# A change to a kernel

A Trainium2 kernel in raw Bass. Each change is traced through the code before it is run; then its result is given, and at the end why.

## The inputs

From the reference program:

~~~python
D_MODEL = 1024
BATCH = 1
SEQ = 512
DEPTH = 2
N_A = DEPTH // 2
N_B = DEPTH - N_A
HEAD_DIM = 64
MEM_LEN = 256
N_MEM_HEADS = 4
MEM_WIDTH = N_MEM_HEADS * HEAD_DIM
MIX_WIDTH = D_MODEL - MEM_WIDTH
CONV_CH = MIX_WIDTH
CONV_WIDTH = 31
N_FOX_HEADS = MIX_WIDTH // HEAD_DIM
D_FF = 2816
FFN_CONV_WIDTH = 3
BLOCK_Q = 128
RMS_EPS = 1e-6
LN_EPS = 1e-5
GRID_W = 64
CHUNK = 128
Q_BLOCK = 128
D_A = D_MODEL // 2
H_A = 8
HD_A = D_A // H_A
D_B = D_MODEL // 2
H_B = D_B // HEAD_DIM
KV_HEADS = 2
Q_PER_KV = H_B // KV_HEADS
D_KV = KV_HEADS * HEAD_DIM
ROPE_AXIS_DIM = HEAD_DIM // 2
ROPE_THETA = 10000.0
EPS = 1e-6
SPLITS = (D_A, D_A, D_A, D_B, D_KV, D_KV, D_B)
D_IN = sum(SPLITS)
D_MIX = D_A + D_B
_drawn_inputs = setup_inputs
def setup_inputs(seed=0):
    out = dict(first_inputs(seed))
    for name, value in second_inputs(seed + 1).items():
        if name != "x":
            out[name + "_2"] = value
    return out
def setup_inputs(seed=0):
    import zlib
    import numpy as np
    out = dict(_drawn_inputs(seed))
    spreads = {}
    factors = {'ln_b': 2.724, 'g_mem': 6.029, 'ln_a_b_2': 3.948, 'q_norm_g_2': 8.0, 'k_norm_g_2': 8.0}
    for name, (base, spread) in spreads.items():
        noise = np.random.default_rng([zlib.crc32(name.encode()), seed]).standard_normal(out[name].shape)
        drawn = base * np.exp(spread * noise) if base else spread * noise
        out[name] = __import__('jax').numpy.asarray(drawn.astype(out[name].dtype))
    for name, factor in factors.items():
        out[name] = (out[name] * factor).astype(out[name].dtype)
    return out
~~~

## The kernel

This version passes the check below. Parts that the changes do not touch are left out, as marked.

~~~python
from contextlib import ExitStack
import concourse.bass as bass
from concourse import mybir
P = 128
T = 512
TM = 256
D = 1024
KT = D // P
HD = 64
MIX = 768
MT = MIX // P
CW = 31
Q = 32
NQ = P // Q
# ... lines 15 to 18 left out
DFF = 2816
FT = DFF // P
QT = T // P
UNIT = KT * P
SLOTS = 4
LINE = 256
AHEAD = SLOTS - 1
N_FOX = 12
N_MEM = 4
N_GQA = 8
DA = 512
AT = DA // P
# ... lines 31 to 36 left out
DOWN_UNITS = DOWN_PER_TILE * KT
# ... lines 38 to 45 left out
QM_UNIT, Q_UNIT, F_UNIT = 0, 2, 2 + MT
K_UNIT = (9, 10, 12, 14, 16, 18)
V_UNIT = (11, 13, 15, 17, 19, 20)
B_UNITS = F_UNIT + 1 + 2 * MT
# ... lines 50 to 52 left out
U_IN2 = U_DN1 + DOWN_UNITS
IN2_UNITS = DFF // P
ATT_FIRST = 9
# ... lines 56 to 60 left out
L2_UNITS = IN2_UNITS + KT
UNITS = U_IN2 + 2 * L2_UNITS
def accs_before(u):
    n = u
    for first in (U_DN0, U_DN1):
        inside = min(max(u - first, 0), DOWN_UNITS)
        n -= inside - inside // DOWN_PER_TILE
    return n
PARAMS = {}
def _place_params():
    at = 0
# ... lines 72 to 86 left out
        self.sem, self.engine, self.n, self.at = sem, engine, 0, 0
# ... lines 88 to 96 left out
def two_blocks(nc, wstream, xT, memT, params, consts, rope, wsT, sbT, post_rows, out):
# ... lines 98 to 102 left out
    MUL, ADD, SUB = ALU.mult, ALU.add, ALU.subtract
    ctx = ExitStack()
    with ctx:
        start = (nc.sbuf_base + 31) // 32 * 32
        cursor = [start]
        def put(name, shape, dt, at=None):
            size = 4 if dt != bf16 else 2
            for n in shape[1:]:
                size *= n
            size = (size + 31) // 32 * 32
            where = cursor[0] if at is None else at
            if at is None:
                cursor[0] += size
            return nc.alloc_sbuf_tensor_at(name, shape, dt, offset=where)
        x = put("x", [P, KT, T], f32)
        xs_at = cursor[0]
        xs_hi = put("xs_hi", [P, KT, T], f32r)
        xs_lo = put("xs_lo", [P, KT, T], f32r)
        raw = [put(f"raw{s}", [P, UNIT], f32) for s in range(SLOTS)]
        w_hi = [put(f"w_hi{s}", [P, KT, P], f32r) for s in range(SLOTS)]
        w_lo = [put(f"w_lo{s}", [P, KT, P], f32r) for s in range(SLOTS)]
        fs_at = cursor[0]
# ... lines 125 to 129 left out
        prob = [put(f"prob{i}", [P, 2, T], f32, fs_at + i * 2 * T * 4) for i in range(2)]
# ... lines 131 to 133 left out
        rstd = put("rstd", [P, T], f32)
# ... lines 135 to 143 left out
        head_r = put("head_r", [P, 40], f32)
        nraw = put("nraw", [P, 2], f32)
        nmax = put("nmax", [P, 4], f32)
        rsum = put("rsum", [P, 4], f32)
        rinv = put("rinv", [P, 4], f32)
# ... lines 149 to 160 left out
        def region():
            at = [h0]
# ... lines 163 to 179 left out
        take = region()
        hid_hi = take("hid_hi", [P, FT, T], f32r)
        hid_lo = take("hid_lo", [P, FT, T], f32r)
        take = region()
# ... lines 184 to 203 left out
        take = region()
# ... lines 205 to 209 left out
        vm1 = take("vm1", [P, 2, TM])
        pt1 = [[take(f"pt1_{n}_{i}", [P, QT, T]) for i in range(2)] for n in range(2)]
# ... lines 212 to 227 stand in the diff
        sb_sb = take("sb_sb", [P, AT, P])
        k_lo = put("k_lo", [P, 2, T], f32r, take.at())
# ... lines 230 to 236 stand in the diff
        two_banks = [banks[:, 2 * i:2 * i + 2, :] for i in range(4)]
        bank = [two_banks[i // 2][:, i % 2, :] for i in range(8)]
        acc = bank[0:2]
        b_stat, b_cast = bank[2], bank[3]
        b_s = [bank[0], bank[1], bank[4], bank[5]]
        b_vt = [bank[6], bank[7]]
        b_mix = bank[7]
        b_turn = [bank[7], bank[6]]
# ... lines 245 to 250 stand in the diff
        TURNED_LAST = QT - 1 + KT - HEAD_BANKS + 1
        LAST_BANKS = (bank[2], bank[3], bank[5], bank[6], bank[7])
# ... lines 253 to 264 left out
        def sem(name):
            return ctx.enter_context(nc.semaphore(name))
# ... lines 267 to 277 left out
        unit_in = [sem(f"unit_in{s}") for s in range(SLOTS)]
        unit_hi = sem("unit_hi")
        unit_lo = sem("unit_lo")
        unit_used = sem("unit_used")
        acc_free = sem("acc_free")
        consts_b = sem("consts_b")
        g_in_ok = sem("g_in_ok")
        split_hi = sem("split_hi")
# ... lines 286 to 310 left out
        vt_down = sem("vt_down")
        at_s = sem("at_s")
        at_max = sem("at_max")
        at_exp = sem("at_exp")
        at_inv = sem("at_inv")
        at_p = sem("at_p")
        at_t = sem("at_t")
# ... lines 318 to 323 stand in the diff
        tap0 = sem("tap0")
        taps = sem("taps")
# ... lines 326 to 343 left out
        yb_ok = sem("yb_ok")
# ... lines 345 to 356 left out
        def attention(name, heads, causal, q_of, k_of, v_of, pt, keys, gates, tile0, read, banks=tight):
# ... lines 358 to 370 left out
        def half(h):
            return slice(HD * (h % 2), HD * (h % 2) + HD)
        def mem_attention(name, qm, kv, vm, pt, read, banks=tight):
# ... lines 374 to 378 left out
        (SP_A, SP_YA, SP_F0, SP_Q, SP_KV, SP_YF, SP_F1, SP_C0, SP_YC0, SP_C1, SP_C1_LAST, SP_YC1) = range(12)
        XF_A, XF_O0, XF_Q, XF_KV, XF_O1, XF_C = range(6)
        att_m0 = mem_attention("m0", qm0, mem_kv0, vm0, [pt0], lambda p: (o_down, p + 1), spaced)
        att_m1 = mem_attention("m1", qm1, mem_kv1, vm1, pt1, lambda p: (o_down, 2 + p + 1), spaced)
        att_f = attention(
            "fox", N_FOX, True,
            lambda h, qt: qf[half(h), h // 2, qt * P:(qt + 1) * P],
            lambda h, nk: kf[half(h), h // 2, 0:nk],
            lambda h, kt: vf[:, kt, h * HD:(h + 1) * HD], pt1, T, gates, 0,
            lambda p: (o_down, 4 + p + 1) if p < MT - 2 else (split_lo, KT * SP_YF + 2 + p + 1), spaced)
        att_g = [attention(
# ... lines 390 to 397 stand in the diff
        def keys_of(a, qt):
            return (qt + 1) * P if a.causal else a.keys
# ... lines 400 to 405 stand in the diff
        def b_pair(i):
            p = (i - B_LATE) // QT
            if i < B_LATE or (i - B_LATE) % QT:
                return None
            return (att_m1, p) if p < 2 else (att_f, p - 2)
        def a_steps(j, k):
            return [i for i, at in enumerate(A_AT) if at == (j, k)]
        def b_steps(j, k):
            return [i for i, at in enumerate(B_AT) if at == (j, k)]
        def pair_ended(s):
            return (s - 5) // QT if s >= 5 and (s - 5) % QT == 0 else None
# ... lines 417 to 438 left out
        VT_M0, VT_M1, VT_F, VT_C0, VT_C1, VT_END = 0, 2, 4, 4 + MT, 5 + MT, 6 + MT
        block = ctx.enter_context(nc.Block())
        @block.sync
        def _(sp):
            def weights(u):
                if u >= SLOTS:
                    sp.wait_ge(unit_lo, u - SLOTS + 1)
                sp.dma_start(raw[u % SLOTS][:], wstream[u]).then_inc(unit_in[u % SLOTS], 16)
            def x_tiles(i):
                sp.dma_start(x[:, 2 * i:2 * i + 2, :], xT[:, 2 * i:2 * i + 2, :]).then_inc(x_in[i], 16)
            weights(0)
            sp.dma_start(par[:, 0:FIRST_PARAMS], params[:, 0:FIRST_PARAMS]).then_inc(gains_in, 16)
            for i in range(4):
                sp.dma_start(memx[:, 2 * i:2 * i + 2, :], memT[:, 2 * i:2 * i + 2, :]).then_inc(mem_in[i], 16)
            weights(1)
            weights(2)
            x_tiles(0)
            weights(3)
            x_tiles(1)
            weights(4)
            x_tiles(2)
            x_tiles(3)
            sp.dma_start(par[:, FIRST_PARAMS:], params[:, FIRST_PARAMS:]).then_inc(params_in, 16)
# ... lines 462 to 475 stand in the diff
                    sp.dma_start(out[:, q, c], o_sb(2 * q + c)).then_inc(out_done, 16)
            sp.wait_ge(out_done, 16 * KT)
        @block.gpsimd
        def _(pool):
            def low(s, u):
                pool.wait_ge(unit_hi, u + 1)
                nc.gpsimd.tensor_tensor(w_lo[s][:].rearrange("p k c -> p (k c)"), raw[s][:],
                                        w_hi[s][:].rearrange("p k c -> p (k c)").bitcast(f32),
                                        SUB).then_inc(unit_lo, 1)
            def scale_block(a, i):
                nk = keys_of(a, i % QT)
                b = a.i0 + i
# ... lines 488 to 495 stand in the diff
            def lows(first, end):
                n = (end - first) // SLOTS
# ... lines 498 to 512 left out
            pool.wait_ge(unit_lo, 3)
            low(3, 3)
            low(0, 4)
            pool.wait_ge(unit_lo, 6)
# ... lines 517 to 537 left out
            for l in range(2):
                u0 = U_IN2 + l * L2_UNITS
# ... lines 540 to 546 left out
        def _(act):
# ... lines 548 to 555 left out
            def high_for(step):
                u = step + AHEAD
                if u < UNITS:
                    high(u)
            def split(no, gain, source, ready=None):
                for k in range(KT):
                    if ready is not None:
                        ready(k)
                    kw = {} if gain is None else {"scale": col(gain, k)}
# ... lines 565 to 576 left out
            def residual(first, name, no, gain, change):
                for m in range(KT):
                    if first + m != U_OUT0 and m < KT - 1:
                        high_for(first + m)
                    if m == KT - 1:
                        for k in range(KT - 1):
                            tile_free(change, first + m, k)
                            A(xs_hi[:, k, :], x[:, k, :], ACT.Copy, scale=col(gain, k)).then_inc(split_hi, 1)
                    act.wait_ge(acc_free, accs_before(first + m) + 1)
                    square(name, m, x[:, m, :])
                A(xs_hi[:, KT - 1, :], x[:, KT - 1, :], ACT.Copy, scale=col(gain, KT - 1)).then_inc(split_hi, 1)
                act.wait_ge(split_lo, KT * (no + 1))
                high_for(first + KT - 1)
            def attend(a, hook):
                pairs = a.heads // 2
                for i in range(a.n + 5):
                    if 2 <= i <= a.n + 1:
                        odd_down(a, i - 2)
                    if i < a.n:
                        exponentials(a, i)
                    if i >= 8 and i % QT == 0 and i // QT - 2 < pairs:
                        hook(i // QT - 2)
            def exponentials(a, i):
# ... lines 600 to 612 stand in the diff
                act.wait_ge(at_t, 2 * (a.i0 + i) + 2)
                if qt == 0 and a.p0 + p:
                    act.wait_ge(at_o, 2 * (a.p0 + p + 1 - len(a.pts)))
                A(pt_of(a, p)[1][:, 0:nt, qt * P:(qt + 1) * P], a.t[1][:, 0:nt * P].rearrange("p (k q) -> p k q", q=P),
                  ACT.Copy).then_inc(at_pt_odd, 1)
            def out_high(a):
                def hook(p):
                    act.wait_ge(at_o, 2 * (a.p0 + p) + 2)
                    A(xs_hi[:, a.tile0 + p, :], a.o[(a.p0 + p) % len(a.o)][:], ACT.Copy).then_inc(split_hi, 1)
                return hook
            def values_down(no, dst, src_bank):
                act.wait_ge(vt_up, no + 1)
                A(dst, src_bank, ACT.Copy).then_inc(vt_down, 1)
            def ffn(l, up, dn, name):
# ... lines 627 to 629 left out
                with act.Fori(0, FT // 2) as g:
                    for j in range(2):
# ... lines 632 to 636 left out
                        for e, (src, dst) in enumerate(((u_g, t_g), (u_v, t_v))):
# ... lines 638 to 641 left out
                            A(dst[:], src[:, 2:T + 2], ACT.Identity, scale=par[:, bass.ds(ch * 3 + (w0 + 2), 1)],
                              bias=par[:, bass.ds(ch + b0, 1)]).then_inc(tap0, 1)
# ... lines 644 to 798 left out
            for l in range(2):
# ... lines 800 to 804 left out
                if l == 1:
                    squares_of_x(2)
                    for k in range(KT):
# ... lines 808 to 810 left out
                        A(xs_hi[:, k, HEAD:T], turned_last(k), ACT.Copy,
                          scale=col("pre_g1", k)).then_inc(split_hi, 1)
# ... lines 813 to 818 left out
                def token_norm():
                    for t in range(AT):
# ... lines 821 to 824 left out
                        A(va[:, t, :], va[:, t, :], ACT.Identity, scale=col(f"lna_g{l}", t),
                          bias=col(f"lna_b{l}", t)).then_inc(s_act, 1)
# ... lines 827 to 846 left out
                def squares_of_o(c, q):
# ... lines 848 to 854 left out
                    A((sq_qk, va_tok)[c][:, q, :], (b_first, b_second)[c][q][:], ACT.Square,
                      accum_out=ss[:, n:n + 1]).then_inc(ss_ok, 1)
                def squares_of_x(q):
                    act.wait_ge(x_new, x_parts(0, q, 1))
                    unread = (va[:, 0:2, :], va[:, 2:4, :], ga[:, 0:2, :], ua[:, 0:2, :])[q]
                    A(unread.rearrange("p a t -> p (a t)").rearrange("p (k t) -> p k t", t=P),
                      x[:, :, q * P:(q + 1) * P], ACT.Square, accum_out=x_ss[:, q:q + 1]).then_inc(x_ss_ok, 1)
                for j in range(3, IN2_UNITS):
# ... lines 863 to 876 left out
                    for n, (_, i) in enumerate(steps_in(j)):
# ... lines 878 to 881 left out
                        if l == 0 and j == 9 and n == 1:
                            x_turned(5)
# ... lines 884 to 891 stand in the diff
                        tokens(2)
                    if j == 11:
                        centred_square(2)
                        centred_square(3)
                    act.wait_ge(acc_free, a0 + j)
                    for t in range(3) if j == 3 else (j - 1,) if j <= 5 else ():
                        A(sq_qk[:, t, :], qk[:, t, :], ACT.Square).then_inc(q_sq, 1)
                        A(qk[:, t, :], qk[:, t, :], ACT.Copy,
                          scale=col(f"qn{l}" if t < 4 else f"kn{l}")).then_inc(q_gain, 1)
# ... lines 901 to 908 left out
                    if j in (12, 16):
                        for t in (0, 1) if j == 12 else (2, 3):
                            A(gb[:, t, :], gb[:, t, :], ACT.Silu).then_inc(gb_silu, 1)
                    if j >= 20:
                        for t in (0, 1) if j == 20 else (2,):
                            A(ga[:, t % 2, :], ga[:, t % 2, :], ACT.Silu).then_inc(ga_silu, 1)
                def released(k):
                    if k < KT - 1:
# ... lines 917 to 934 stand in the diff
                for q in range(QT):
                    squares_of_o(0, q)
# ... lines 937 to 941 left out
                high_for(u0 + IN2_UNITS + QT + 1)
# ... lines 943 to 947 left out
                if l == 0:
                    for k in range(KT):
                        act.wait_ge(turned, QT - 1 + max(k - HEAD_BANKS + 1, 0))
                        A(xs_hi[:, k, 0:HEAD], turned_head(k), ACT.Copy,
                          scale=col("pre_g1", k)).then_inc(split_hi, 1)
# ... lines 953 to 955 left out
        def _(dve):
            V = nc.vector
            own = Tally(dve_did, dve)
            def take_acc(u, a):
                dve.wait_ge(unit_used, u + 1)
                return acc[a % 2]
            def scaled(dst, u, width=T, by=None, factor=None, bank=None):
                src = take_acc(u, accs_before(u))
                if bank is not None:
                    src = bank
                by = rstd if by is None else by
                p = dst.shape[0]
                if factor is None:
                    V.tensor_tensor(dst, src[0:p, 0:width], by[0:p, 0:width], MUL).then_inc(acc_free, 1)
                else:
                    V.scalar_tensor_tensor(out=dst, in0=src[0:p, 0:width], scalar=factor, in1=by[0:p, 0:width],
                                           op0=MUL, op1=MUL).then_inc(acc_free, 1)
            def split(no, gain, source, ready=None):
                for k in range(KT):
                    dve.wait_ge(split_hi, KT * no + k + 1)
                    kw = 1.0 if gain is None else col(gain, k)
                    V.scalar_tensor_tensor(out=xs_lo[:, k, :], in0=source(k), scalar=kw,
                                           in1=xs_hi[:, k, :].bitcast(f32), op0=MUL, op1=SUB).then_inc(split_lo, 1)
            def add_square(name, k):
                base = norm_at[name][1]
                dve.wait_ge(squared, base + k + 1)
                src = (sq_va if name in ("ln0", "ln1") else sq)[(base + k) % 2][:]
# ... lines 983 to 1085 left out
            def even_down(a, i):
                p, qt = i // QT, i % QT
                nt = keys_of(a, qt) // P
                dve.wait_ge(at_t, 2 * (a.i0 + i) + 1)
                if qt == 0 and a.p0 + p:
                    dve.wait_ge(at_o, 2 * (a.p0 + p + 1 - len(a.pts)))
                V.tensor_copy(pt_of(a, p)[0][:, 0:nt, qt * P:(qt + 1) * P],
                              a.t[0][:, 0:nt * P].rearrange("p (k q) -> p k q", q=P)).then_inc(at_pt_even, 1)
# ... lines 1094 to 1297 left out
            def y_low(k):
                dve.wait_ge(split_hi, KT * SP_YF + k + 1)
                src = qm1[:, k, :] if k < 2 else qf[:, k - 2, :] if k < KT - 2 else att_f.o[0][:]
                V.tensor_tensor(xs_lo[:, k, :], src, xs_hi[:, k, :].bitcast(f32), SUB).then_inc(split_lo, 1)
# ... lines 1302 to 1352 left out
            for l in range(2):
                u0 = U_IN2 + l * L2_UNITS
                a0 = accs_before(u0)
                entry = "fin" if l == 0 else "pre1"
                invert(entry)
                spread(entry, rstd)
# ... lines 1359 to 1364 stand in the diff
                        dve.wait_ge(rope_ok, nth)
                    dve.wait_ge(q_gain, nth + 1)
                    own.link(V.stream_shuffle(roped[:], qk[:, t, :], HALF_TURN))
                    own.did(V.tensor_tensor(roped[:], roped[:], rope_sb[:, 1, :], MUL))
                    own.link(V.tensor_tensor(qk[:, t, :], qk[:, t, :], rope_sb[:, 0, :], MUL))
                    V.tensor_tensor(qk[:, t, :], qk[:, t, :], roped[:], ADD).then_inc(rope_ok, 1)
# ... lines 1371 to 1374 left out
                def q_low(p):
                    dve.wait_ge(qk_hi, 12 * l + (2 if p == 0 else 6 + 2 * p))
                    for e in range(2):
                        V.tensor_tensor(q_stack[p % 2][e][half(1 - e), :], qk[half(e), p, :],
                                        q_stack[p % 2][e][half(e), :].bitcast(f32), SUB).then_inc(qk_lo, 1)
# ... lines 1380 to 1385 left out
                def va_sum(t):
                    dve.wait_ge(acc_free, a0 + 6 + t + 1)
# ... lines 1388 to 1392 left out
                    if t == AT - 1:
# ... lines 1394 to 1396 left out
                def centred(t):
                    if t == 0:
# ... lines 1399 to 1406 stand in the diff
                    dve.wait_ge(z_up, AT * l + t + 1)
                    z = b_mix[:].rearrange("p (c i) -> p c i", i=P)
                    own.link(V.tensor_tensor(z, z, sb_sb[:, t:t + 1, :].to_broadcast([P, QT, P]), ADD))
                    V.tensor_tensor(ua[:, t, :], b_mix[:], ua[:, t, :], MUL).then_inc(z_down, 1)
                def ya(t):
                    dve.wait_ge(ga_silu, AT * l + t + 1)
                    dve.wait_ge(z_down, AT * l + t + 1)
                    V.tensor_tensor(ua[:, t, :], ua[:, t, :], ga[:, t % 2, :], MUL).then_inc(ya_ok, 1)
                def y_low(k, source):
                    dve.wait_ge(split_hi, KT * no + k + 1)
                    V.tensor_tensor(xs_lo[:, k, :], source, xs_hi[:, k, :].bitcast(f32), SUB).then_inc(split_lo, 1)
                for j in range(IN2_UNITS):
# ... lines 1419 to 1426 left out
                    for n, (_, i) in enumerate(steps_in(j)):
                        if j == 18 and n == 1:
# ... lines 1429 to 1454 stand in the diff
                        rope(1)
                        rope(2)
# ... lines 1457 to 1467 stand in the diff
                    if j == 10:
                        for t in (0, 1):
# ... lines 1470 to 1475 left out
                    if j == 14:
                        dve.wait_ge(cast_up, cast_no[f"ln{l}"] + 1)
                        for t in range(AT):
                            V.tensor_tensor(va[:, t, :], va[:, t, :], cast_bank(f"ln{l}")[:],
                                            MUL).then_inc(s_norm if t < AT - 1 else cast_down, 1)
                    if j >= 20:
                        ya(j - 20)
# ... lines 1483 to 1494 stand in the diff
                                           in1=g_post[:, c, :], op0=MUL, op1=MUL).then_inc(acc_free, 1)
                def row_root(q):
# ... lines 1497 to 1515 left out
                def entry_low(k, no, columns, src):
                    dve.wait_ge(split_hi, KT * no + k + 1)
                    V.scalar_tensor_tensor(out=xs_lo[:, k, columns], in0=src, scalar=col("pre_g1", k),
                                           in1=xs_hi[:, k, columns].bitcast(f32), op0=MUL, op1=SUB).then_inc(split_lo, 1)
# ... lines 1520 to 1532 left out
        def _(pe):
            MM = nc.tensor.matmul
# ... lines 1535 to 1538 left out
            def unit(u, a, hi=xs_hi, lo=xs_lo, width=T, first=None, hook=None, g=0, first_sem=None, lead=0,
                     before=(), freed=None, wait_acc=True,
# ... lines 1541 to 1557 left out
            def two_units(u, a, first, before=()):
                for e in range(2):
                    pe.wait_ge(unit_lo, u + e + 1)
                for k in range(KT):
# ... lines 1562 to 1565 left out
                    for e in range(2):
                        if k == 0:
                            pe.wait_ge(acc_free, a - 1 + e)
# ... lines 1569 to 1582 left out
                last.then_inc(turned, 1)
            def turn_rest(k):
                pe.wait_ge(split_lo, KT * SP_C1 + k - HEAD_BANKS + 1)
# ... lines 1586 to 1593 stand in the diff
                    pe.wait_ge(split_lo, first + k + 1)
                    for q in range(QT):
                        last = token_products(b_first[q][:], slot, k % 2, k, q, k == 0, k == KT - 1)
                    if k % 2 == 1:
                        last.then_inc(unit_used, 1)
                for q in range(QT):
                    for k in range(KT):
                        slot = (u + QT + k // 2) % SLOTS
                        if q == 0 and k % 2 == 0:
                            pe.wait_ge(unit_lo, u + QT + k // 2 + 1)
                        if l == 0 and q == QT - 1 and k == 0:
                            pe.wait_ge(acc_free, a + QT + 2)
                            pe.wait_ge(ss_ok, QT + 2)
                            turn(0)
                        if l == 0 and q == QT - 1 and k == 6:
                            turn(1)
                        last = token_products(b_second[q][:], slot, k % 2, k, q, k == 0, k == KT - 1)
                        if q < QT - 1 and k == KT - 1:
                            last.then_inc(o_ready, 1)
                        if q == QT - 1 and k % 2 == 1:
                            last.then_inc(unit_used, 1)
# ... lines 1615 to 1702 left out
            def transposes(a, i):
                b = a.i0 + i
                for e in range(2):
                    pe.wait_ge(at_p, 2 * b + e + 1)
                    if b:
                        pe.wait_ge(at_pt_odd if e else at_pt_even, b)
                    for k in range(keys_of(a, i % QT) // P):
                        last = nc.tensor.transpose(a.t[e][:, k * P:(k + 1) * P],
                                                   prob[b % 2][:, e, k * P:(k + 1) * P], ident)
                    last.then_inc(at_t, 1)
            def output(a, p):
                n = a.p0 + p
                pe.wait_ge(at_pt_even, a.i0 + QT * (p + 1))
                pe.wait_ge(at_pt_odd, a.i0 + QT * (p + 1))
                n1 = n - len(a.o)
                if n1 >= 0:
                    b = [c for c in attentions if c.p0 <= n1][-1]
                    s, v = b.read(n1 - b.p0)
                    pe.wait_ge(s, v)
                nt = a.keys // P
                for k in range(nt):
                    q0 = k * P if a.causal else 0
                    for e in range(2):
                        last = MM(a.o[n % len(a.o)][half(e), q0:T], a.v_of(2 * p + e, k), pt_of(a, p)[e][:, k, q0:T],
                                  start=(k == 0), stop=(k == nt - 1))
                        if k == nt - 1:
                            last.then_inc(at_o, 1)
# ... lines 1730 to 1930 left out
            for j in range(B_UNITS):
# ... lines 1932 to 1934 left out
                unit(U_B + j, accs_before(U_B) + j,
                     first=KT * SP_Q if j == 0 else KT * SP_KV if j == F_UNIT else None,
                     hook={3: lambda: stat("b")} if j == 0 else {3: lambda: cast("b")} if j == 1 else None,
                     before=before, freed=xs_free if j in (F_UNIT - 1, B_UNITS - 1) else None)
# ... lines 1939 to 1946 left out
            for l in range(2):
                u0 = U_IN2 + l * L2_UNITS
                a0 = accs_before(u0)
# ... lines 1950 to 1963 left out
                HEADS_AT = {
# ... lines 1965 to 1984 left out
                def total_va():
                    pe.wait_ge(xt_down, KT)
                    pe.wait_ge(s_sum, 1 + l)
                    MM(b_mix[:], ones, sum_va[:], start=True, stop=True).then_inc(sum_up, 1)
                def to_tokens(c):
                    if c == 0:
                        pe.wait_ge(s_act, AT * (l + 1))
# ... lines 1992 to 1996 left out
                def spatial(t):
# ... lines 1998 to 2000 left out
                    else:
                        pe.wait_ge(z_down, AT * l + t)
                    for c in range(QT):
                        for h in range(2):
                            last = MM(b_mix[HD * h:HD * (h + 1), c * P:(c + 1) * P],
# ... lines 2006 to 2023 stand in the diff
                    enter_second(u0, a0)
                for j in range(3, IN2_UNITS):
                    before = [(k, lambda i=i: attention_step(i)) for k, i in steps_in(j)] + HEADS_AT.get(j, [])
                    if l == 0 and j in (8, 9):
                        before += [(1 + 2 * i, lambda k=4 * (j - 8) + i: x_turn(k)) for i in range(4)]
                    if j == 10:
                        before.append((5, total_va))
# ... lines 2031 to 2038 left out
                    if j == 18:
                        before.append((4, lambda: spatial(0)))
                    if j == 19:
                        before.append((3, lambda: spatial(2)))
                    unit(u0 + j, a0 + j, before=before, freed=xs_free if j == IN2_UNITS - 1 else None)
                    if j == 17:
                        to_tokens(3)
                    if j == 18:
# ... lines 2047 to 2053 stand in the diff
    pad = -rows % (KT * P)
    w = np.concatenate([w, np.zeros((pad, cols), w.dtype)]) if pad else w
    w = w.reshape(-1, KT, P, cols // P, P)
    return np.ascontiguousarray(w.transpose(3, 0, 2, 1, 4)).reshape(-1, P, UNIT)
def _pairs(w, first, second):
    import numpy as np
    a, b = _tiles(w[:, first]), _tiles(w[:, second])
    return np.stack([a, b], 1).reshape(-1, P, UNIT)
def _heads_by_pair(n_groups_first):
    return [c for t in range(4) for h in (t, t + 4) for c in range(h * HD, (h + 1) * HD)]
def _stream(a):
# ... lines 2065 to 2068 left out
    order = _heads_by_pair(4)
# ... lines 2070 to 2073 left out
    for l in range(2):
        if l == 1:
# ... lines 2076 to 2078 left out
            parts += [kv[[K_UNIT.index(j) if j in K_UNIT else MT + V_UNIT.index(j)
                          for j in range(F_UNIT + 1, B_UNITS)]]]
            parts += [_tiles(np.concatenate([out[MIX:], out[:MIX]]))]
        up = a["w_up"][l]
        parts += [_pairs(up, slice(0, DFF), slice(DFF, 2 * DFF)), _tiles(a["w_down"][l])]
    for l in range(2):
        w = a["w_in_2"][l]
# ... lines 2086 to 2092 stand in the diff
    import numpy as np
    cols = np.zeros((P, N_PARAMS), np.float32)
    def put(name, v):
        v = np.asarray(v)
        if v.ndim == 1:
            v = v[:, None]
        n = v.shape[0] // P
        v = v.reshape(n, P, -1).transpose(1, 0, 2).reshape(P, -1)
        cols[:, PARAMS[name]:PARAMS[name] + v.shape[1]] = v
# ... lines 2102 to 2122 left out
def _consts():
# ... lines 2124 to 2133 left out
    c[:, 3 * P + 2 + N_FOX:] = np.tile(np.eye(Q), (NQ, 1))
# ... lines 2135 to 2167 left out
~~~

## The check

Each version is built for the chip and then run in the instruction-level simulator with its race detector on. The run must end, and the outputs must be finite and agree with the reference within bounds. A version can fail by a data race, a semaphore race, a deadlock, NaN or inf, wrong values, a read of memory that it has not written, or a refusal by the build. The simulator fills memory that was never written with NaN and refuses most reads of bytes that still belong to an earlier tile.

## Change 1, to the kernel above

~~~diff
--- before.py
+++ after.py
@@ -212,16 +212,20 @@
         fl = [take(f"fl{i}", [P, T]) for i in range(4)]
         gates = take("gates", [P, T], f32r)
         take = region()
-        q_stack = [[put("q_stack10", [P, T], f32r, take.at())]]
+        qk_at = take.at()
+        q_stack = [[put("q_stack10", [P, T], f32r, qk_at)]]
         qk = take("qk", [P, 5, T])
         vch = take("vch", [P, T])
         vtok = take("vtok", [P, QT, P])
         va = take("va", [P, AT, T])
+        ua_at = take.at()
         ua = take("ua", [P, AT, T])
         q_stack.insert(0, [put(f"q_stack0{e}", [P, T], f32r, take.at() + e * T * 4) for e in range(2)])
         ga = take("ga", [P, 2, T])
         gb = take("gb", [P, AT, T])
+        tok_at = take.at()
         va_tok = take("va_tok", [P, QT, DA])
+        sq_at = take.at()
         sq_qk = take("sq_qk", [P, 5, T])
         sum_va, rstd_va, sq_va = sq_qk[:, 0, :], sq_qk[:, 1, :], [sq_qk[:, 2, :], sq_qk[:, 3, :]]
         ws_sb = take("ws_sb", [P, N_GQA, P])
@@ -230,7 +234,19 @@
         rope_sb = take("rope_sb", [P, 2, T])
         q_stack[1].append(put("q_stack11", [P, T], f32r, take.at()))
         roped = take("roped", [P, T])
+        pt_at = take.at()
         pt2 = [take(f"pt2_{i}", [P, QT, T]) for i in range(2)]
+        prob_c = [put(f"prob_c{i}", [P, QT, QT, P], f32, at) for i, at in enumerate((fs_at, ua_at, sq_at))]
+        pt_c = put("pt_c", [P, QT, QT, P], f32, pt_at)
+        swap_c = [put(f"swap_c{i}", [P, 2, QT, P], f32, at)
+                  for i, at in enumerate((pt_at + QT * T * 4, pt_at + 6 * T * 4, tok_at + 2 * T * 4, qk_at + 2 * T * 4,
+                                          qk_at + 4 * T * 4))]
+        def probs_of(batch):
+            return prob_c[0] if batch % 2 == 0 else prob_c[1] if batch == 1 else prob_c[2]
+        def swapped(batch, half):
+            if batch % 2 == 0:
+                return swap_c[half]
+            return swap_c[4] if half else swap_c[2] if batch < 5 else swap_c[3]
         def o_sb(m):
             return pt2[m // QT][:, m % QT, :]
         banks = ctx.enter_context(nc.psum_tensor("banks", [P, 8, T], f32))
@@ -245,6 +261,7 @@
         b_key = bank[5]
         tight = ([two_banks[0], two_banks[2]], bank[6:8], bank[2:4])
         spaced = ([two_banks[1]], bank[4:6], bank[6:7])
+        paired = ([two_banks[1], two_banks[2]], (), bank[6:7])
         b_part, b_fold = bank[4:8], bank[3]
         HEAD = (QT - 1) * P
         HEAD_BANKS = 6
@@ -318,6 +335,8 @@
         at_pt_even = sem("at_pt_even")
         at_pt_odd = sem("at_pt_odd")
         at_o = sem("at_o")
+        swap_in = [sem(f"swap_in{i}") for i in range(2)]
+        turned_p = sem("turned_p")
         f_act = sem("f_act")
         f_done = sem("f_done")
         tap_mid = sem("tap_mid")
@@ -390,8 +409,8 @@
             f"gqa{l}", N_GQA, False,
             lambda h, qt: qk[half(h), h // 2, qt * P:(qt + 1) * P],
             lambda h, nk: qk[half(h), 4, 0:nk],
-            lambda h, kt: vtok[:, kt, HD * (h % 2):HD * (h % 2) + HD], [pt2], T, None, AT,
-            lambda p, l=l: (yb_ok, AT * l + p + 1), spaced) for l in range(2)]
+            lambda h, kt: vtok[:, kt, HD * (h % 2):HD * (h % 2) + HD], [], T, None, AT,
+            lambda p, l=l: (yb_ok, AT * l + p + 1), paired) for l in range(2)]
         for a in att_g:
             a.scale_rows = True
             a.stacked = True
@@ -400,6 +419,16 @@
         def steps_in(j):
             first = KT * (j - ATT_FIRST)
             return [(STEP * s - first, s) for s in range(att_g[0].n + 2) if 0 <= STEP * s - first < KT]
+        def outputs_before(l):
+            return 2 * att_g[0].p0 + 2 * (att_g[0].n // 2) * l
+        def batch_turned(s):
+            return s // 2 - 2 if s % 2 == 0 and s >= 4 else None
+        def batch_weighed(s):
+            return (s - 5) // 2 if s % 2 == 1 and s >= 5 else None
+        def swaps(l, batch):
+            return 16 * QT * QT * ((att_g[0].n // 2 * l + batch) // 2 + 1)
+        def batches(l, batch):
+            return (att_g[0].n // 2) * l + batch + 1
         def b_block(i):
             return (att_m1, i) if i < att_m1.n else (att_f, i - att_m1.n)
         B_BLOCKS = att_m1.n + att_f.n
@@ -462,14 +491,29 @@
             sp.dma_start(cst[:], consts).then_inc(consts_in, 16)
             for u in range(SLOTS + 1, 2 * SLOTS):
                 weights(u)
-            groups = UNITS // SLOTS
+            groups = (U_IN2 + ATT_FIRST + 2 * SLOTS - 1) // SLOTS
             with sp.Fori(2, groups) as g:
                 for s in range(SLOTS):
                     sp.wait_ge(unit_lo, g * SLOTS + s - SLOTS + 1)
                     sp.dma_start(raw[s][:], wstream[g * SLOTS + s]).then_inc(unit_in[s], 16)
-            for u in range(groups * SLOTS, UNITS):
-                sp.wait_ge(unit_lo, u - SLOTS + 1)
-                sp.dma_start(raw[u % SLOTS][:], wstream[u]).then_inc(unit_in[u % SLOTS], 16)
+            def exchange(l, batch):
+                sp.wait_ge(at_p, 2 * (att_g[l].i0 + 2 * batch + 2))
+                if batches(l, batch) > 2:
+                    sp.wait_ge(turned_p, 2 * (batches(l, batch) - 2))
+                for c in range(QT):
+                    for a in range(QT):
+                        sp.dma_start(swapped(batch, a // 2)[Q * c:Q * c + Q, a % 2, :, :],
+                                     probs_of(batch)[Q * a:Q * a + Q, c, :, :]).then_inc(swap_in[batch % 2], 16)
+            loaded = groups * SLOTS
+            for l in range(2):
+                for batch in range(att_g[l].n // 2):
+                    ahead = U_IN2 + l * L2_UNITS + ATT_FIRST + 2 * SLOTS - 1 + (3 * batch + 1) // 2
+                    for u in range(loaded, min(ahead, UNITS)):
+                        weights(u)
+                    loaded = max(loaded, min(ahead, UNITS))
+                    exchange(l, batch)
+            for u in range(loaded, UNITS):
+                weights(u)
             for q in range(QT):
                 for c in range(2):
                     sp.wait_ge(x_new, x_parts(1, q, c))
@@ -488,8 +532,8 @@
                 pool.wait_ge(at_inv, b + 1)
                 for e in range(2):
                     n = 2 * (b % 2) + e
-                    nc.gpsimd.tensor_scalar(prob[b % 2][:, e, 0:nk], prob[b % 2][:, e, 0:nk], rinv[:, n:n + 1],
-                                            1.0, MUL, MUL).then_inc(at_p, 1)
+                    p = probs_of(i // 2)[:, :, 2 * (i % 2) + e, :] if a.stacked else prob[b % 2][:, e, 0:nk]
+                    nc.gpsimd.tensor_scalar(p, p, rinv[:, n:n + 1], 1.0, MUL, MUL).then_inc(at_p, 1)
             def scale_probs(a):
                 for i in range(a.n):
                     scale_block(a, i)
@@ -600,13 +644,24 @@
                 nk = keys_of(a, i % QT)
                 b = a.i0 + i
                 act.wait_ge(at_max, b + 1)
+                if a.stacked:
+                    l = att_g.index(a)
+                    if i % 2 == 0 and batches(l, i // 2) > 2:
+                        act.wait_ge(swap_in[i // 2 % 2], swaps(l, i // 2) - 16 * QT * QT)
+                    if b >= 2:
+                        act.wait_ge(at_inv, b - 1)
+                    for e in range(2):
+                        n = 2 * (b % 2) + e
+                        A(probs_of(i // 2)[:, :, 2 * (i % 2) + e, :],
+                          a.s[b % len(a.s)][:, e, :].rearrange("p (c k) -> p c k", k=P), ACT.Exp, bias=nmax[:, n:n + 1],
+                          scale=head_r[:, 2 * i + e:2 * i + e + 1], accum_out=rsum[:, n:n + 1]).then_inc(at_exp, 1)
+                    return
                 if b >= 2:
                     act.wait_ge(at_t, 2 * (b - 1))
                 for e in range(2):
                     n = 2 * (b % 2) + e
-                    kw = {"scale": head_r[:, 2 * i + e:2 * i + e + 1]} if a.scale_rows else {}
                     A(prob[b % 2][:, e, 0:nk], a.s[b % len(a.s)][:, e, 0:nk], ACT.Exp, bias=nmax[:, n:n + 1],
-                      accum_out=rsum[:, n:n + 1], **kw).then_inc(at_exp, 1)
+                      accum_out=rsum[:, n:n + 1]).then_inc(at_exp, 1)
             def odd_down(a, i):
                 p, qt = i // QT, i % QT
                 nt = keys_of(a, qt) // P
@@ -884,8 +939,6 @@
                             x_turned(6)
                         if i < a.n:
                             exponentials(a, i)
-                        if 1 <= i <= a.n:
-                            odd_down(a, i - 1)
                     if l == 0 and j == 9:
                         x_turned(7)
                     if j == 17:
@@ -917,18 +970,23 @@
                         act.wait_ge(xs_free, (KT - 1) * (XF_C + l) + k + 1)
                     else:
                         act.wait_ge(unit_used, u0 + IN2_UNITS)
-                for p in range(AT):
+                def attended_high(p, k):
                     act.wait_ge(yb_ok, AT * l + p + 1)
-                    released(p)
-                    A(xs_hi[:, p, :], gb[:, p, :], ACT.Copy).then_inc(split_hi, 1)
+                    released(k)
+                    A(xs_hi[:, k, :], gb[:, p, :], ACT.Copy).then_inc(split_hi, 1)
+                for p in range(AT - 1):
+                    attended_high(p, p)
                 for t in range(AT):
                     if t == AT - 1:
+                        high_for(u0 + IN2_UNITS)
                         act.wait_ge(acc_free, a0 + IN2_UNITS)
                         A(ga[:, t % 2, :], ga[:, t % 2, :], ACT.Silu).then_inc(ga_silu, 1)
                     act.wait_ge(ya_ok, AT * l + t + 1)
-                    released(AT + t)
-                    A(xs_hi[:, AT + t, :], ua[:, t, :], ACT.Copy).then_inc(split_hi, 1)
-                for n in range(QT):
+                    released(AT - 1 + t)
+                    A(xs_hi[:, AT - 1 + t, :], ua[:, t, :], ACT.Copy).then_inc(split_hi, 1)
+                high_for(u0 + IN2_UNITS + 1)
+                attended_high(AT - 1, KT - 1)
+                for n in range(2, QT):
                     high_for(u0 + IN2_UNITS + n)
                 act.wait_ge(unit_used, u0 + IN2_UNITS + QT)
                 high_for(u0 + IN2_UNITS + QT)
@@ -1359,6 +1417,12 @@
                 dve.wait_ge(l2_in, 48 * (l + 1))
                 a = att_g[l]
                 no = (SP_YC0, SP_YC1)[l]
+                o0 = outputs_before(l)
+                def values_scaled(u):
+                    src = take_acc(u, accs_before(u))
+                    V.tensor_tensor(vch[:].rearrange("p (t c j) -> p c t j", t=QT, j=Q),
+                                    src[:].rearrange("p (c t j) -> p c t j", c=QT, j=Q),
+                                    rstd[:].rearrange("p (c t j) -> p c t j", c=QT, j=Q), MUL).then_inc(acc_free, 1)
                 def rope(t):
                     nth = 5 * l + t
                     if nth:
@@ -1399,8 +1463,15 @@
                         dve.wait_ge(sum_up, 1 + l + 1)
                     V.scalar_tensor_tensor(out=va[:, t, :], in0=b_mix[:], scalar=-1.0 / DA, in1=va[:, t, :],
                                            op0=MUL, op1=ADD).then_inc(s_cent, 1)
+                def turned_probs(batch):
+                    dve.wait_ge(swap_in[batch % 2], swaps(l, batch))
+                    if batches(l, batch) > 1:
+                        dve.wait_ge(at_o, o0 + 2 * batch)
+                    for half in range(2):
+                        V.transpose(pt_c[:, 2 * half:2 * half + 2, :, :].rearrange("p a m k -> p (a m k)"),
+                                    swapped(batch, half)[:].rearrange("p a m k -> p (a m k)")).then_inc(turned_p, 1)
                 def gated(p):
-                    dve.wait_ge(at_o, 2 * (a.p0 + p) + 2)
+                    dve.wait_ge(at_o, o0 + 4 * p + 4)
                     dve.wait_ge(gb_silu, AT * l + p + 1)
                     V.tensor_tensor(gb[:, p, :], a.o[0][:], gb[:, p, :], MUL).then_inc(yb_ok, 1)
                 def mixed(t):
@@ -1429,26 +1500,26 @@
                             mixed(0)
                         if i < a.n:
                             maxima(a, i)
+                        batch = batch_turned(i)
+                        if batch is not None:
+                            turned_probs(batch)
                         if j == 13:
                             invert(f"ln{l}")
                         if j == 19:
                             mixed(2)
                         if i < a.n:
                             inverses(a, i)
-                        if 1 <= i <= a.n:
-                            even_down(a, i - 1)
                         if j == 9 and n == 0:
                             va_sum(1)
                             va_sum(2)
                         if j == 12 and n == 0:
                             for t in (2, 3):
                                 add_square(f"ln{l}", t)
-                        p = pair_ended(i)
-                        if p == AT - 1:
+                        if i >= 8 and i % QT == 0:
+                            gated(i // QT - 2)
+                        if i == a.n + 1:
                             for k in range(AT - 1):
                                 y_low(k, gb[:, k, :])
-                        if p is not None:
-                            gated(p)
                     if j == 4:
                         rope(0)
                     if j == 5:
@@ -1457,11 +1528,11 @@
                     if j == 6:
                         rope(3)
                         invert(f"qk{l}")
+                        rope(4)
                         q_low(0)
                     if j == 8:
                         k_low()
                     if j == 7:
-                        rope(4)
                         key_norm()
                     if j in (10, 13, 16):
                         q_low((10, 13, 16).index(j) + 1)
@@ -1483,12 +1554,19 @@
                         dve.wait_ge(ya_ok, AT * l + j - 19)
                     dst = (qk[:, j, :] if j < 5 else vch[:] if j == 5 else va[:, j - 6, :] if j < 10
                            else gb[:, j - 10, :] if j < 14 else ua[:, j - 14, :] if j < 18 else ga[:, j % 2, :])
-                    scaled(dst, u0 + j, bank=b_s[2] if j == 2 else None)
+                    if j == 5:
+                        values_scaled(u0 + j)
+                    else:
+                        scaled(dst, u0 + j, bank=b_s[2] if j == 2 else None)
                 ya(2)
-                y_low(3, gb[:, 3, :])
+                for t in range(2):
+                    y_low(AT - 1 + t, ua[:, t, :])
+                turned_probs(a.n // 2 - 1)
+                y_low(AT + 1, ua[:, 2, :])
                 ya(3)
-                for t in range(AT):
-                    y_low(AT + t, ua[:, t, :])
+                y_low(AT + 2, ua[:, 3, :])
+                gated(AT - 1)
+                y_low(KT - 1, gb[:, AT - 1, :])
                 def weighted(c, q):
                     dve.wait_ge(ss_ok, 2 * QT * l + QT * c + q + 1)
                     V.scalar_tensor_tensor(out=o_sb(2 * q + c), in0=(b_first, b_second)[c][q][:], scalar=ROOT_SCALE,
@@ -1586,8 +1664,11 @@
                 for q in range(QT - 1):
                     last = nc.tensor.transpose(turned_head(k)[:, q * P:(q + 1) * P], x[:, k, q * P:(q + 1) * P], ident)
                 last.then_inc(turned, 1)
-            def token_output(l, u, a, first):
+            def token_output(l, u, a, first, before=()):
                 for k in range(KT):
+                    for at, step in before:
+                        if at == k:
+                            step()
                     slot = (u + k // 2) % SLOTS
                     if k % 2 == 0:
                         pe.wait_ge(unit_lo, u + k // 2 + 1)
@@ -2006,18 +2087,33 @@
                                       va_tok[:, c, t * P + HD * h:t * P + HD * (h + 1)], ws_sb[:, 2 * t + h, :],
                                       start=True, stop=True)
                     last.then_inc(z_up, 1)
+                def weigh(batch):
+                    pe.wait_ge(turned_p, 2 * batches(l, batch))
+                    if batch % 2 == 0:
+                        if batch:
+                            pe.wait_ge(yb_ok, AT * l + batch // 2)
+                        elif l:
+                            pe.wait_ge(yb_ok, AT)
+                        else:
+                            s, v = att_f.read(N_FOX // 2 - 1)
+                            pe.wait_ge(s, v)
+                    columns = slice(2 * P * (batch % 2), 2 * P * (batch % 2) + 2 * P)
+                    for k in range(QT):
+                        for e in range(2):
+                            pt = pt_c[:].rearrange("p a (q e) k -> p e q a k", e=2)[:, e, :, :, k * Q:(k + 1) * Q]
+                            last = MM(a.o[0][half(e), columns], a.v_of(e, k), pt, start=k == 0, stop=k == QT - 1)
+                            if k == QT - 1:
+                                last.then_inc(at_o, 1)
                 def attention_step(i):
+                    if i == 0:
+                        pe.wait_ge(vt_down, VT_C0 + l + 1)
                     if i < a.n:
                         if i % QT == 0:
                             pe.wait_ge(qk_lo, 12 * l + 6 + 2 * (i // QT))
                         scores(a, i)
-                    p = pair_ended(i)
-                    if p is not None:
-                        output(a, p)
-                    if i == 1:
-                        pe.wait_ge(vt_down, VT_C0 + l + 1)
-                    if 1 <= i <= a.n:
-                        transposes(a, i - 1)
+                    batch = batch_weighed(i)
+                    if batch is not None:
+                        weigh(batch)
                 if l == 0:
                     enter_first(u0, a0)
                 else:
@@ -2047,7 +2143,8 @@
                         spatial(1)
                     if j == 19:
                         spatial(3)
-                token_output(l, u0 + IN2_UNITS, a0 + IN2_UNITS, KT * (SP_YC0, SP_YC1)[l])
+                token_output(l, u0 + IN2_UNITS, a0 + IN2_UNITS, KT * (SP_YC0, SP_YC1)[l],
+                             before=[(4, lambda: weigh(a.n // 2 - 1))])
 def _tiles(w):
     import numpy as np
     rows, cols = w.shape
@@ -2086,7 +2183,8 @@
         u, v, g, q, k, vv, gb = np.split(w, np.cumsum([DA, DA, DA, DA, P, P]), axis=1)
         parts += [_tiles(m) for m in (q[:, order], k, vv, v, gb[:, order], u, g)]
         w = a["w_out_2"][l]
-        w = np.concatenate([w[DA:][order], w[:DA]])
+        heads = w[DA:][order]
+        w = np.concatenate([heads[:DA - P], w[:DA], heads[DA - P:]])
         parts.append(w.reshape(KT // 2, 2, P, 2, T).transpose(3, 0, 2, 1, 4).reshape(KT, P, UNIT))
     return np.concatenate(parts)
 def _params(a):
~~~

### Trace

1. The hunks, in order.
- Buffers: `prob_c` (8192 B each) at `fs_at`, `ua_at`, `sq_at`; `pt_c` on `pt2[0]`; `swap_c` (4096 B each) on the halves of `pt2[1]`, on `va_tok[:,2:4]`, on `qk[:,2:4]`, and on `qk[:,4]` plus `vch`.
- Banks and semaphores: `paired` gives scores banks 2,3 and 4,5, output bank 6; new `swap_in[2]`, `turned_p`; index helpers.
- SP: exchange DMAs between weight loads. Pool: scales strided slices. ACT: exponentials into `prob_c`, `odd_down` gone, new xs_hi order.
- DVE: `values_scaled`, `turned_probs`, gating, `even_down` gone, `rope(4)` earlier.
- PE: `weigh` replaces transposes and output; `token_output` gets a hook; host weights are reordered.

2. Schedule. `ahead` advances 1.5 units per two blocks, and `j == 18` has a second step, so STEP appears to be 6. With n = 16 that gives steps 0,1 in j=9; 2 in 10; 3 in 11; 4,5 in 12; 6 in 13; 7 in 14; 8,9 in 15; 10 in 16; 11 in 17; 12,13 in 18; 14 in 19; 15 in 20; 16,17 in 21. Batch b is blocks 2b and 2b+1, turned at step 2b+4, weighed at 2b+5. Batch 7 is turned after the loop and weighed at `token_output` k=4.

3. Does the data land right? `swapped[...][Q*c:Q*c+Q, a % 2, :, :]` receives `probs[Q*a:Q*a+Q, c]`: partition 32c+r holds query 32a+r, keys 128c..128c+127. `V.transpose` works in 32×32 blocks, as the Trainium skill's VectorE page states, so `pt_c[32c+j, a, m, 32t+r]` is query 32a+r, key 128c+32t+j. `weigh` slice k=t contracts over (c,j). `values_scaled` puts source column 128c+32t+j at 128t+32c+j, so tile t transposed has partition 32c+j for the same key. The moving order `e q a k` gives column 128q+32a+r within the batch's 256. Values and probabilities agree.

4. PSUM. `start=k == 0` clears bits of all of bank 6 on the written quadrants. The odd batch starts when the even batch's group is complete; the PSUM page says only bits are cleared, so columns 0:256 keep their data. The two heads write partitions 0-63 and 64-127, different quadrants. An even batch overwrites after `yb_ok` AT*l + batch//2: weigh(2) waits 1, given by gated(0) at DVE step 8, before PE step 9. At l=1, weigh(0) waits 4. Closed.

5. Scores in banks 4,5 at step 1: is `b_key` (bank 5) still read? `key_norm` is at j=7 and `k_low` at j=8; `scores(0)` waits `qk_lo` 12l+6, the two of q_low(0) and four of the key. Closed. For bank 6 and the turning of x, PE step 5 follows `exponentials(3)` if the left-out score wait follows `len(a.s)`; `x_turned(7)` precedes that on ACT.

6. Semaphore counts. Each exchange is 16 DMAs of 16, 256 in all. `swaps(0,0)=256`, `swaps(0,2)=512`, `swaps(1,7)=256*8=2048`. Can a later batch of that parity fill an earlier wait? Exchange b waits `turned_p` 2*(batches-2), so the earlier DVE wait has passed; ACT's wait precedes the block whose `at_p` starts exchange b. Each wait is for the full count, as the DMA page requires.

7. Source reuse. `prob_c[0]` at batch 2: ACT waits `swaps(l,2) - 256`, which is batch 0 landed. `prob_c[1]` on `ua` is only batch 1; DVE waits its swap at step 6 (j=13) and writes `ua` at j=14. `prob_c[2]` on `sq_qk[:,0:4]` starts at step 6. The last adds on `sq_va` are at j=12, before `maxima(6)` on DVE; `total_va` is at j=10. Any later use of `rstd_va` is in left-out lines; the printed j=14 multiply takes `cast_bank`.

8. Destination reuse. `va_tok[:,2:4]` serves batches 1 and 3. Batch 3 is turned at step 10; `tokens(2)` at j=17 follows `exponentials(11)`, whose `at_max` comes from DVE after that turn. `qk[:,2:4]` serves batches 5 and 7: exchange(5) needs block 11, j=17, and `q_low(3)`, the last reader, ran on DVE at j=16. `qk[:,4]` and `vch` from batch 1: `k_low` was at j=8, and `vt_down` is awaited at step 0. `pt_c` is rewritten only after `at_o` o0+2*batch; for batch 7 that is o0+14, supplied by weigh(6) at step 17.

9. Waits lost with the removed blocks. ACT's `at_t` wait covered three things: `prob`, `rsum` and `rinv`. The first is now `swap_in`, the second `at_inv` b-1. For `rinv`: can `inverses(b)` overwrite columns that Pool's `scale_block(b-2)` still reads? `turned_probs` at even step i proves only blocks up to i-3 scaled, and `even_down`'s `at_t` wait is gone too. Only a wait on `at_p` inside `inverses` would close it, and its body is left out. This stays open as a possible race.

10. Does SP stall the weights? Before exchange(b) it loads through u0+15+(3b+1)//2. b=0: through u0+15, the last needing low of u0+11, whose high is issued at j=8, ahead of block 1 in j=9. b=3: through u0+20, needing low of u0+16 (high at j=13), with block 7 at j=14. b=7: through u0+26, needing low of u0+22 (high at j=19), with block 15 at j=20. Conversely, ACT at j=20 wants u0+23, already loaded. `groups*SLOTS` is at most U_IN2+16, equal to the first `ahead`, so no unit is skipped or repeated. No cycle.

11. The tail. ACT emits k=0..2 from gb, 3..6 from ua, 7 from gb[3]; the host order is `heads[:384]`, `w[:DA]`, `heads[384:]`, which matches. DVE: y_low(0..2) at step 17, ya(2), y_low(3), y_low(4), turn 7, y_low(5), ya(3), y_low(6), gated(3), y_low(7). PE runs k=0..3, then weigh(7), whose `turned_p` 8*2 needs only y_low up to k=4. ACT's `high_for(u0+22)` needs unit u0+21 used; `high_for(u0+23)` needs u0+22, used at k=1. `weigh(6)` waits `yb_ok` 3 from gated(2), at DVE step 16, which waits `at_o` o0+12 from weigh(5) at PE step 15. No loop.

12. Does `token_output` k=0..3 overwrite bank 6 while pair 3's first half waits there? `b_first`'s banks are left out. The score banks are free by then: split_lo for k=0 follows exponentials(15) on ACT.

13. Operands: ACT, Pool and PE patterns have at most three free dimensions; `values_scaled` has one PSUM input; the DMAs move 32 partitions through dim 0 on both sides. `rope(4)` at j=6 waits `q_gain` 5l+5, issued at ACT j=5. The `vt_down` wait moves from step 1 to step 0; the value transposes are in left-out lines.

14. Weighing. Every printed count, address and order agrees. The riskiest new access is the exchange into `qk`, `vch` and `va_tok`, closed by `sp.wait_ge(at_p, 2 * (att_g[l].i0 + 2 * batch + 2))` and the DVE order behind it. The `rinv` reuse of step 9 is the main residual risk, a data race if `inverses` has no wait of its own. The printed lines show no certain fault, so a pass is forecast.

Verdict before the run: it passes the check (chance of passing: 60 in 100).

### Result

The version passed the check. It also gave the right result on a Trainium2 chip.

## Why change 1 passed

A near version failed with a semaphore race:

~~~text
SemaphoreRace: DVE (I-4733) waits for semaphore $163 swap_in >= 256, which can be met by SP (I-245) (incremented it to 16), SP (I-246) (incremented it to 32), SP (I-247) (incremented it to 48), SP (I-248) (incremented it to 64), SP (I-249) (incremented it to 80), SP (I-250) (incremented it to 96), SP (I-251) (incremented it to 112), SP (I-252) (incremented it to 128), SP (I-253) (incremented it to 144), SP (I-254) (incremented it to 160), SP (I-255) (incremented it to 176), SP (I-256) (incremented it to 192), SP (I-257) (incremented it to 208), SP (I-258) (incremented it to 224), SP (I-259) (incremented it to 240), SP (I-260) (incremented it to 256) and also by SP (I-250) (incremented it to  [cut]
~~~

From that version to this one:

~~~diff
--- before.py
+++ after.py
@@ -336,5 +336,5 @@
         at_pt_odd = sem("at_pt_odd")
         at_o = sem("at_o")
-        swap_in = sem("swap_in")
+        swap_in = [sem(f"swap_in{i}") for i in range(2)]
         turned_p = sem("turned_p")
         f_act = sem("f_act")
@@ -426,4 +426,6 @@
         def batch_weighed(s):
             return (s - 5) // 2 if s % 2 == 1 and s >= 5 else None
+        def swaps(l, batch):
+            return 16 * QT * QT * ((att_g[0].n // 2 * l + batch) // 2 + 1)
         def batches(l, batch):
             return (att_g[0].n // 2) * l + batch + 1
@@ -502,5 +504,5 @@
                     for a in range(QT):
                         sp.dma_start(swapped(batch, a // 2)[Q * c:Q * c + Q, a % 2, :, :],
-                                     probs_of(batch)[Q * a:Q * a + Q, c, :, :]).then_inc(swap_in, 16)
+                                     probs_of(batch)[Q * a:Q * a + Q, c, :, :]).then_inc(swap_in[batch % 2], 16)
             loaded = groups * SLOTS
             for l in range(2):
@@ -646,5 +648,5 @@
                     l = att_g.index(a)
                     if i % 2 == 0 and batches(l, i // 2) > 2:
-                        act.wait_ge(swap_in, 16 * QT * QT * (batches(l, i // 2) - 2))
+                        act.wait_ge(swap_in[i // 2 % 2], swaps(l, i // 2) - 16 * QT * QT)
                     if b >= 2:
                         act.wait_ge(at_inv, b - 1)
@@ -1463,5 +1465,5 @@
                                            op0=MUL, op1=ADD).then_inc(s_cent, 1)
                 def turned_probs(batch):
-                    dve.wait_ge(swap_in, 16 * QT * QT * batches(l, batch))
+                    dve.wait_ge(swap_in[batch % 2], swaps(l, batch))
                     if batches(l, batch) > 1:
                         dve.wait_ge(at_o, o0 + 2 * batch)
~~~

The place most easily broken is the completion count of the exchanges. `exchange` waits on `turned_p` only when `batches(l, batch) > 2`, so exchanges 0 and 1 can be in flight together.

The near version put both on one `swap_in`. The message shows DVE's wait for 256 met by I-245 to I-260, 16 DMAs of 16, and also by another set starting at I-250. That set is cut, but batch 0 has only those 16 DMAs and exchange 2 waits until batch 0 is turned, so what it adds can only be batch 1's DMAs. Batch 1 could then supply part of the 256 while some of batch 0's blocks had not landed. The DMA page of the Trainium skill states the rule: when two DMAs in flight share one semaphore, the later one's completions can fill a wait for the earlier one's count, so each in-flight slot needs its own. The 16 DMAs of one batch may share one, since the wait is for all of them. On a chip the near version is not run.

Here `.then_inc(swap_in[batch % 2], 16)` separates neighbours. Batch b and batch b-2 still share a semaphore, but `sp.wait_ge(turned_p, 2 * (batches(l, batch) - 2))` holds exchange b until batch b-2 is turned, hence after DVE's wait for `swaps(l, batch)`. ACT's wait for `swaps(l, i // 2) - 16 * QT * QT` stands before the block whose `at_p` admits exchange b. Each wait is thus met only by the full 256 of every same-parity batch that it counts; DVE's waits are 256 for batch 0, 512 for batch 2, 2048 for batch 7 at l=1.

The trace in hindsight. The forecast was right. Step 6 decided it: it asked whether a later batch of the same parity could fill an earlier wait and closed it with `turned_p`. It did not say why one shared semaphore would fail.

Step 9 is false in "Only a wait on `at_p` inside `inverses` would close it": `maxima(a, i)` runs earlier on DVE in the same step, so a wait there would order it too. Both bodies are left out. The pass settles that doubt for the simulator's check, not which line orders `rinv`.

Steps 5, 7, 12 and 13 rested partly on left-out lines: the scores wait, `rstd_va`, the banks of `b_first`, the value transposes. The result leaves no fault there that the check sees.

To carry over. When a change lets two batches of DMAs that are waited for separately be in flight together, check that they count on different semaphores, and that each reuse of a semaphore is held behind the wait on its previous batch's full count, or behind all the increments which that wait counts.
